# A change to a kernel

A Trainium2 kernel in raw Bass. Each change is traced through the code before it is run; then its result is given, and at the end why.

## The inputs

From the reference program:

~~~python
D_MODEL = 1024
BATCH = 1
SEQ = 128
DEPTH = 2
DEC_BATCH = 1
DEC_SEQ = 1024
PAST_LEN = 128
GRID_W = 64
N_MIXERS = 3
N_SC = len(range(0, DEPTH, N_MIXERS))
N_MLA = len(range(1, DEPTH, N_MIXERS))
N_HY = len(range(2, DEPTH, N_MIXERS))
D_FF = 4 * D_MODEL
MOD_CHUNKS = 6
EPS = 1e-6
N_HEADS = 16
QK_NOPE = 64
ROPE_DIM = 32
AXIS_ROPE = ROPE_DIM // 2
QK_DIM = QK_NOPE + ROPE_DIM
V_DIM = 64
Q_RANK = 384
KV_RANK = 256
ROPE_THETA = 10000.0
Q_BLOCK = 128
HY_EMB = 33
HY_BANDS = (HY_EMB - 1) // 2
HY_ORDER = 64
HY_TARGET = 1e-2
HY_FAST = 0.3
HY_SLOW = 1.5
kernel_name = 'hybrid_conv_mla_hyena_diffusion_step'
F32 = jnp.float32
~~~

The reference program's inputs, by name, type and shape:

~~~text
x_prompt: float32 [1, 128, 1024]
x_sample: float32 [1, 1024, 1024]
cache_ckv: float32 [1, 1, 128, 256]
cache_kpe: float32 [1, 1, 128, 32]
c: float32 [1, 1024]
c_ctx: float32 [1024]
norm1_g: float32 [2, 1024]
norm2_g: float32 [2, 1024]
mod_w: float32 [2, 1024, 6144]
mod_b: float32 [2, 6144]
mlp_w1: float32 [2, 1024, 4096]
mlp_w2: float32 [2, 4096, 1024]
sc_w_in: float32 [1, 1024, 3072]
sc_conv_w: float32 [1, 3, 1024]
sc_conv_b: float32 [1, 1024]
sc_w_out: float32 [1, 1024, 1024]
mla_w_dq: float32 [1, 1024, 384]
mla_q_norm_g: float32 [1, 384]
mla_w_uq: float32 [1, 384, 1536]
mla_w_dkv: float32 [1, 1024, 288]
mla_kv_norm_g: float32 [1, 256]
mla_w_ukv: float32 [1, 256, 2048]
mla_qn_g: float32 [1, 96]
mla_kn_g: float32 [1, 96]
mla_w_o: float32 [1, 1024, 1024]
hy_w_in: float32 [0, 1024, 3072]
hy_conv_w: float32 [0, 3, 3072]
hy_conv_b: float32 [0, 3072]
hy_f_w0: float32 [0, 33, 64]
hy_f_b0: float32 [0, 64]
hy_f_w1: float32 [0, 64, 64]
hy_f_b1: float32 [0, 64]
hy_f_w2: float32 [0, 64, 64]
hy_f_b2: float32 [0, 64]
hy_f_w3: float32 [0, 64, 2048]
hy_sin_freq: float32 [0, 64]
hy_bias: float32 [0, 1024]
hy_w_out: float32 [0, 1024, 1024]
~~~

## The kernel

This version passes the check below. Parts that the changes do not touch are left out, as marked.

~~~python
from contextlib import ExitStack
import concourse.bass as bass
from concourse import mybir
from concourse.alu_op_type import AluOpType as ALU
ACT = mybir.ActivationFunctionType
AX_X = mybir.AxisListType.X
F32 = mybir.dt.float32
F32R = mybir.dt.float32r
ds = bass.ds
P = 128
D = 1024
KT = D // P
NS, NP = 1024, 128
N = NS + NP
# ... lines 15 to 17 left out
FF = 4 * D
HT = 4
CHUNKS = FF // (HT * P)
MODS = 6 * KT
FIRST_MODS = 2 * KT
LATER_MODS = 2 * MODS - FIRST_MODS
EPS = 1e-6
HEADS, NOPE, ROPE, QK, VD = 16, 64, 32, 96, 64
QR, KVR = 384, 256
QT, CT = QR // P, KVR // P
KEYS = N + 128
KTILES = KEYS // P
PROMPT_K, CACHE_K = 8, 9
PAIRS = HEADS // 2
AUG = NT
QROWS = QK + AUG
SCALE = float(QK) ** -0.5
WSLOT = 1024
LAYERS = 2
STEPS = 19
STEP = [(k, q * 512, 512, q) for q in range(2) for k in (0, 1, 2, 3, 4, 5, 6, 7, CACHE_K)] + [(PROMPT_K, NS, NP, 2)]
PR = 3
LAG = 3
SPLIT_AT = 4
# ... lines 42 to 55 stand in the diff
DOWN_ORDER = [(0, 0), (0, 1), (0, 2), (1, 0), (1, 1), (0, 3), (1, 2), (1, 3)]
BLOCKS_IN, BLOCKS_OUT, BLOCKS_CHUNK = 3 * KT, KT, 2 * HT
MLP_BLOCKS = CHUNKS * BLOCKS_CHUNK
B_IN = 0
B_OUT = B_IN + BLOCKS_IN
B_MLP0 = B_OUT + BLOCKS_OUT
B_LAT = B_MLP0 + MLP_BLOCKS
B_ATT = B_LAT + QT + CT + 1
B_WO = B_ATT + 2 * PAIRS
B_MLP1 = B_WO + BLOCKS_OUT
B_END = B_MLP1 + MLP_BLOCKS
VEC = {}
_row = 0
for _name, _rows in (("norm1_g", 2 * KT), ("norm2_g", 2 * KT), ("conv_w", 3 * KT), ("conv_b", KT),
                     ("c", KT), ("c_ctx", KT), ("q_norm_g", QT), ("kv_norm_g", CT), ("qn_col", 1), ("kn_col", 1)):
    VEC[_name] = (_row, _row + _rows)
    _row += _rows
VROWS = _row
def block_words(b):
    if B_ATT <= b < B_WO:
        return QT * 2 * QK + CT * 2 * NOPE if (b - B_ATT) % 2 == 0 else CT * 2 * VD
    return WSLOT
def raw_loaded(b):
    return 16 * (b // 2 + 1)
def block_stages(b):
    if B_ATT <= b < B_WO:
        return 0
    for start in (B_MLP0, B_MLP1):
        if start <= b < start + MLP_BLOCKS:
            return 1 if (b - start) % BLOCKS_CHUNK < HT else 2
# ... lines 86 to 98 left out
class Place:
    def __init__(self, **at):
        self.at, self.step, self.i = dict(at), {}, None
    def enter(self, i, **step):
        self.i, self.step, self.entered = i, step, dict(self.at)
    def leave(self, turns):
        for k, n in self.step.items():
            assert self.at[k] - self.entered[k] == n, (k, self.at[k] - self.entered[k], n)
            self.at[k] = self.entered[k] + n * turns
        for k in self.at:
            assert k in self.step or self.at[k] == self.entered[k], k
        self.i, self.step = None, {}
    def count(self, key, back=0, f=lambda n: n):
        n = self.at[key] - back
        v = f(n)
        if self.i is None or not self.step.get(key):
            return v
        return self.i * (f(n + self.step[key]) - v) + v
def build(nc, T, outs):
    y_t, new_ckv, new_kpe = outs
    with ExitStack() as ctx:
# ... lines 120 to 122 left out
        def at(name, shape, dt, offset):
            return nc.alloc_sbuf_tensor_at(name, shape, dt, offset=offset)
        def new(name, shape, dt=F32):
            words = 1
            for n in shape[1:]:
                words *= n
            t = at(name, shape, dt, cursor[0])
            cursor[0] += (words * 4 + 31) // 32 * 32
            return t
# ... lines 132 to 135 left out
        mod_bias = new("mod_bias", [P, 2 * MODS])
        mod = new("mod", [P, 2 * MODS, 2])
# ... lines 138 to 143 left out
        assert 2 * D >= 2 * NT * ROPE + KTILES * ROPE + N
        mod_acc = new("mod_acc", [P, 2, 2])
        scale_bias = new("scale_bias", [P, KT])
        gain = new("gain", [P, 4, KT, 2])
        root = new("root", [P, NT])
        row_shift = new("row_shift", [P, 2, NC])
        rstd = new("rstd", [P, N])
        rot_cos, rot_sin, rot_a, rot_b = (
            at(f"rot{k}", [P, NT, ROPE], F32, cursor[0] - N * 4 + k * NT * ROPE * 4) for k in range(4))
        kpe = new("kpe", [P, KTILES, ROPE])
        kpe_sq = new("kpe_sq", [P, KTILES])
        g_q = new("g_q", [P, QK])
        g_k = new("g_k", [P, QK])
        g_col = new("g_col", [P, 1])
        w_raw = [new(f"w_raw{s}", [P, WSLOT]) for s in range(2)]
        w_hi = [new(f"w_hi{s}", [P, WSLOT], F32R) for s in range(2)]
        w_lo = [new(f"w_lo{s}", [P, WSLOT], F32R) for s in range(2)]
        G0 = cursor[0]
        v32 = new("v32", [P, KT, N])
        hid_hi = at("hid_hi", [P, HT, N], F32R, G0)
        hid_lo = at("hid_lo", [P, HT, N], F32R, G0 + HT * N * 4)
        mod_shift = at("mod_shift", [P, KT, WSLOT], F32, G0)
        mod_junk = at("mod_junk", [P, WSLOT], F32, G0 + KT * WSLOT * 4)
        ql = at("ql", [P, QT, N], F32, G0)
        ckv = at("ckv", [P, CT, KEYS], F32, G0 + QT * N * 4)
# ... lines 169 to 177 stand in the diff
        ckv_lo = at("ckv_lo", [P, CT, KEYS], F32R, H0 + 2 * QT * N * 4 + CT * KEYS * 4)
        A0 = H0 + 2 * QT * N * 4 + 2 * CT * KEYS * 4
        x = new("x", [P, KT, N])
        mod_raw = [new(f"mod_raw{s}", [P, WSLOT]) for s in range(2)]
        TW = N + 4
        tmp = [new(f"tmp{s}", [P, TW]) for s in range(3)]
        TOP = cursor[0]
        assert TOP <= nc.sbuf_usable_end, (TOP, nc.sbuf_usable_end)
        cursor[0] = A0
        q_tok = new("q_tok", [P, NT, 2, QK])
        k_tok = new("k_tok", [P, KTILES, 2, QK])
        v_hi = new("v_hi", [P, KTILES, 3 * VD], F32R)
        v_lo = new("v_lo", [P, KTILES, 3 * VD], F32R)
        qT_hi = [new(f"qT_hi{s}", [QROWS, N], F32R) for s in range(2)]
        qT_lo = [new(f"qT_lo{s}", [QROWS, N], F32R) for s in range(2)]
        kT_hi = [new(f"kT_hi{s}", [QROWS, KEYS], F32R) for s in range(2)]
        kT_lo = [new(f"kT_lo{s}", [QROWS, KEYS], F32R) for s in range(2)]
        p32, p_lo, p_hi = [], [], []
        for s in range(PR):
            p32.append(new(f"p32_{s}", [P, BANK]))
            p_lo.append(at(f"p_lo{s}", [P, BANK], F32R, cursor[0] - BANK * 4))
            p_hi.append(new(f"p_hi{s}", [P, BANK], F32R))
# ... lines 200 to 203 left out
        assert cursor[0] <= nc.sbuf_usable_end
# ... lines 205 to 215 left out
        def shift_of(n):
            return n // 2 * MODS + n % 2 * 3 * KT
# ... lines 218 to 242 left out
        mod_done = sem("mod_done")
# ... lines 244 to 303 left out
        def _(sp):
            L = Place(b=0, m=FIRST_MODS)
            def load(index, words=WSLOT):
                s = L.at["b"] % 2
                src = wall[ds(index, 1), :, 0:words].rearrange("a p n -> p (a n)")
                sp.lower_ap_dma(src)
                if L.i is not None or L.at["b"] >= 2:
                    sp.wait_ge(w_lo_done, L.count("b", 1))
                sp.dma_start(w_raw[s][:, 0:words], src).then_inc(w_loaded[s], 16)
                L.at["b"] += 1
            def load_mod(index):
                s = L.at["m"] % 2
                src = mod_rows[ds(index, 1), :, :].rearrange("a p n -> p (a n)")
                sp.lower_ap_dma(src)
                if L.i is not None or L.at["m"] >= FIRST_MODS + 2:
                    sp.wait_ge(mod_done, L.count("m", 1))
                sp.dma_start(mod_raw[s][:, :], src).then_inc(m_loaded[s], 16)
                L.at["m"] += 1
            sp.dma_start(vec[:, :], T["vecs"]).then_inc(vec_loaded, 16)
            sp.dma_start(ident[:, :], T["ident"]).then_inc(const_in, 16)
            sp.dma_start(mod_bias[:, :], T["mod_bias"]).then_inc(const_in, 16)
            def load_x(j):
                sp.dma_start(x[:, j, :], T["x_t"][:, j, :]).then_inc(x_loaded[j], 16)
            def load_shift(k):
                sp.dma_start(mod_shift[:, k, :], T["mod_cols"][k]).then_inc(shift_loaded[k], 16)
            def load_scale(k):
                sp.dma_start(mod_scale[:, k, :], T["scale_rows"][k]).then_inc(scale_loaded[k], 16)
# ... lines 331 to 334 left out
            load(0)
            load(1)
# ... lines 337 to 340 left out
                load_scale(k)
            def load_in(f, m):
                for k in range(3):
                    load(f * 3 + k)
                    load_mod(m + k)
            load_mod(0)
            load_mod(1)
            load(2)
            load_mod(2)
            load_in(1, 3)
            sp.dma_start(kpe[:, CACHE_K, :], T["cache_kpe"][0, 0]).then_inc(gains_in, 16)
            sp.dma_start(g_q[:, :], T["mla_qn_g"].to_broadcast([P, QK])).then_inc(gains_in, 16)
            sp.dma_start(g_k[:, :], T["mla_kn_g"].to_broadcast([P, QK])).then_inc(gains_in, 16)
            with sp.Fori(1, KT // 2) as i:
                L.enter(i - 1, b=6, m=6)
                for f in range(2):
                    load_in(i * 2 + f, i * 6 + 3 * f)
                L.leave(KT // 2 - 1)
            with sp.Fori(0, KT // 2) as i:
                L.enter(i, b=2, m=2)
                for j in range(2):
                    load(i * 2 + (B_OUT + j))
# ... lines 363 to 375 stand in the diff
                load(B_LAT + 1)
                sp.wait_ge(mod_done, 2 * MODS)
                sp.dma_start(trig[:, :, :, :], T["trig"]).then_inc(gains_in, 16)
                sp.wait_ge(stage_done, stages_through(B_LAT - 1))
                sp.dma_start(ckv[:, :, N:KEYS], T["cache_t"]).then_inc(cache_loaded, 16)
                for k in range(2, QT + CT + 1):
                    load(B_LAT + k)
                with sp.Fori(0, PAIRS) as p:
                    L.enter(p, b=2)
                    load(p * 2 + B_ATT, block_words(B_ATT))
                    load(p * 2 + (B_ATT + 1), block_words(B_ATT + 1))
                    L.leave(PAIRS)
                load(B_WO)
                load(B_WO + 1)
                sp.wait_ge(sums_used, 3 + 3 * PAIRS)
                sp.dma_start(x[:, :, :], x_dram).then_inc(x_back, 16)
                with sp.Fori(1, KT // 2) as i:
                    L.enter(i - 1, b=2)
                    for j in range(2):
                        load(i * 2 + (B_WO + j))
                    L.leave(KT // 2 - 1)
                load_mlp(B_MLP1, False)
            for j in range(KT):
                sp.wait_ge(stage_free, STAGES - KT + j + 1)
                sp.dma_start(y_t[:, j, :], x[:, j, :]).then_inc(y_stored, 16)
            sp.wait_ge(y_stored, 16 * KT)
        @block.gpsimd
        def _(pool):
# ... lines 404 to 408 left out
            def split_lo(words=WSLOT):
# ... lines 410 to 414 left out
            def split_pairs(n):
                with pool.Fori(0, n) as i:
                    L.enter(i, b=2)
                    split_lo()
                    split_lo()
                    L.leave(n)
# ... lines 421 to 446 left out
            if LAYERS > 1:
                split_pairs((B_ATT - B_LAT) // 2)
            if LAYERS > 1:
# ... lines 450 to 465 left out
                with pool.Fori(0, PAIRS - 1) as p:
                    L.enter(p, b=2)
                    A.enter(p, j=2 * STEPS, sq=U_QK, n=3)
                    for head in range(2):
                        for j in range(STEPS):
# ... lines 471 to 473 left out
                            if j == SPLIT_AT:
                                split_lo(block_words(B_ATT + 1) if head == 0 else WSLOT)
                    A.leave(PAIRS - 1)
                    L.leave(PAIRS - 1)
# ... lines 478 to 483 left out
        def _(act):
            L = Place(b=0, s=2, hid=0, acc=0)
            C = dict(rms=0, t=0, norm=0, free=KT - 1, first=0)
            A = Place(j=0, u=0, r=0, p=0)
            def split_hi(words=WSLOT):
# ... lines 489 to 493 left out
                elif L.i is not None or b >= 2:
# ... lines 495 to 497 left out
            def square(src, t, width):
                if L.i is not None or L.at["acc"] >= 2:
# ... lines 500 to 509 left out
            def first_norm():
                for j in range(KT):
                    act.wait_ge(t_done, C["t"] + 1)
                    for a, z, c in SEGS:
                        ins = act.activation(h_hi[:, j, a:z], tmp[j % 2][:, a:z], ACT.Identity,
# ... lines 515 to 517 left out
            def high_tile(n, j):
                for a, z, c in SEGS:
                    ins = act.activation(h_hi[:, j, a:z], x[:, j, a:z], ACT.Identity, scale=gain[:, n, j, c:c + 1])
                ins.then_inc(h_hi_done, 1)
            def high_shifts(n):
                shift = shift_of(n)
                act.activation(h_hi[:, :, N:HN], mod[:, shift:shift + KT, :], ACT.Copy).then_inc(shift_hi, 1)
# ... lines 525 to 540 left out
            def out_blocks(n):
                with act.Fori(0, KT // 2 - 1) as i:
                    L.enter(i, b=2, s=2, acc=2)
# ... lines 544 to 547 left out
                    L.leave(KT // 2 - 1)
# ... lines 549 to 566 left out
            def relu_of_product(k):
# ... lines 568 to 570 left out
                    ins = act.activation(tmp[0][:, a:z], tmp[0][:, a:z], ACT.Relu, bias=row_shift[:, k % 2, c:c + 1])
                ins.then_inc(relu_done, 1)
                act.wait_ge(relu_done, L.count("hid", -1))
                act.wait_ge(hid_lo_done, L.count("hid"))
                act.activation(tmp[1][:, 0:N], tmp[0][:, 0:N], ACT.Square).then_inc(hid_squared, 1)
                act.wait_ge(hid_squared, k + 1 + C["first"])
            def whole_high(n, j):
                act.wait_ge(t_done, C["t"] + 1)
                for a, z, c in SEGS:
                    ins = act.activation(h_hi[:, j, a:z], tmp[j % 2][:, a:z], ACT.Identity,
                                         bias=mod[:, shift_of(n) + j, c:c + 1])
                ins.then_inc(h_hi_done, 1)
                C["t"] += 1
            def chunk(split_last=True, first=None, before_norm=None):
                for k in range(2 * HT):
                    if k < HT:
                        if first is None:
                            relu_of_stage()
                        else:
                            if k < HT - 1:
                                split_hi()
                            relu_of_product(k)
                        act.activation(hid_hi[:, k, :], tmp[1][:, 0:N], ACT.Copy).then_inc(hid_hi_done, 1)
# ... lines 594 to 600 stand in the diff
                            if before_norm is not None:
                                j = 2 * (k - HT) + half
                                if j == 0:
                                    high_shifts(before_norm)
                                stream_square(j, half)
                                high_tile(before_norm, j)
                    if (first is None or k >= HT - 1) and (split_last or k < 2 * HT - 2):
                        split_hi()
                if first is not None:
                    C["first"] += HT
            def mlp(layer):
                chunk(first=2 * layer + 1)
                with act.Fori(1, CHUNKS - 1) as c:
                    L.enter(c - 1, b=2 * HT, s=3 * HT, hid=HT)
                    chunk()
                    L.leave(CHUNKS - 2)
                last = layer == LAYERS - 1
                chunk(not last, None, None if last else 2)
            act.wait_ge(vec_loaded, 16)
            for k, name in enumerate(("c", "c_ctx")):
                a, z = VEC[name]
                ins = act.activation(cond_tmp[:, :, k], vec[:, a:z], ACT.Exp, scale=-1.0)
            ins.then_inc(cond_act, 1)
# ... lines 624 to 633 left out
            act.wait_ge(mod_done, FIRST_MODS)
            first_norm()
            def in_blocks(last=False):
                for k in range(6):
# ... lines 638 to 642 left out
                    if not (last and k == 5):
                        split_hi()
            with act.Fori(0, KT // 2 - 1) as i:
                L.enter(i, b=6, s=6)
                in_blocks()
                L.leave(KT // 2 - 1)
            in_blocks(True)
            act.wait_ge(stage_free, L.at["s"] - 3)
            for j in range(KT):
# ... lines 652 to 656 left out
                act.activation(h_hi[:, j, 0:N], v32[:, j, :], ACT.Copy).then_inc(h_hi_done, 1)
            out_blocks(1)
            mlp(0)
            if LAYERS > 1:
                def latent_high(hi, t, n, free=None):
                    for j in range(n):
                        if free is not None:
# ... lines 664 to 790 left out
                def pair(last, p):
                    for pos in range(2 * STEPS):
# ... lines 793 to 796 left out
                        if pos == LAG - 1:
                            if last:
# ... lines 799 to 805 left out
                        if pos == TURN_Q + LAG and not last:
                            turn_part(U_V + U_TURN + U_QK + U_MAX, False)
                        if pos == TURN_K + LAG and not last:
                            turn_part(U_V + U_TURN + U_QK + U_MAX, True)
                            A.at["u"] += U_MAX
                        if j == SPLIT_AT and not last:
                            split_hi(block_words(B_ATT + 1) if head == 0 else WSLOT)
# ... lines 813 to 826 left out
                with act.Fori(0, PAIRS - 1) as p:
                    L.enter(p, b=2)
                    A.enter(p, j=2 * STEPS, u=U_PAIR, r=1, p=1)
                    pair(False, p)
                    A.leave(PAIRS - 1)
                    L.leave(PAIRS - 1)
# ... lines 833 to 837 left out
        def _(pe):
            L = Place(b=0, s=2, hid=0)
            C = dict(turn=0, acc=0, h=0, rms=0, norm=0)
            def three(outs, k, first, last, lhs, rhs):
                ins = None
                for n, (a, b) in enumerate(((0, 0), (0, 1), (1, 0))):
                    for out, cols in outs:
                        ins = pe.matmul(out, lhs[a], rhs[b](cols), start=first and n == 0, stop=last and n == 2)
# ... lines 846 to 866 left out
            def weights(ahead=0):
                pe.wait_ge(w_lo_done, L.count("b", -1 - ahead))
            def skewed_blocks(ready, wide=False):
                for k in range(KT + SKEW):
# ... lines 871 to 876 left out
                    for n in range(2):
# ... lines 878 to 886 left out
                        ins = three(token_tiles(s, wide), t, t == 0, t == KT - 1,
                                    [w_hi[slot][:, t * P:(t + 1) * P], w_lo[slot][:, t * P:(t + 1) * P]],
                                    [lambda c, h=h: h[:, t, tile_cols(c, wide)] for h in (h_hi, h_lo)])
# ... lines 890 to 912 left out
            def h_block(ready=None, free=None, wide=False):
                weights()
                stage(lambda k: k * P, KT, (h_hi, h_lo), ready, free, wide)
# ... lines 916 to 930 left out
            def turn(pieces, out_free):
# ... lines 932 to 934 left out
                for k, (src, rows_) in enumerate(pieces):
# ... lines 936 to 954 left out
            def first_down_block():
                weights()
                slot = L.at["b"] % 2
                for half, t in DOWN_ORDER:
                    if t == 0:
                        pe.wait_ge(stage_free, L.count("s", 1 - half))
                    if half == 0:
                        pe.wait_ge(hid_lo_done, L.count("hid", -t - 1))
                    v = stage_ps(L.at["s"] + half)
                    w = t * 2 * P + half * P
                    ins = three([(v[:, c, :], c) for c in range(3)], t, t == 0, t == HT - 1,
                                [w_hi[slot][:, w:w + P], w_lo[slot][:, w:w + P]],
                                [lambda c, h=h: h[:, t, c * TB:(c + 1) * TB] for h in (hid_hi, hid_lo)])
                    if t == HT - 1:
# ... lines 969 to 971 left out
            def chunk(behind_norm=None):
                if behind_norm:
                    skewed_blocks(behind_norm, True)
                for k in range(2 * HT):
                    if k < HT:
                        if not (behind_norm and k < 2):
                            h_block(wide=behind_norm is not None)
                    elif k == HT:
                        first_down_block()
                    else:
                        weights()
                        for half in range(2):
                            stage(lambda t: t * 2 * P + half * P, HT, (hid_hi, hid_lo))
                        L.at["b"] += 1
                L.at["hid"] += HT
            def mlp():
                chunk(h_ready(C["h"]))
                C["h"] += 2 * KT
                pe.wait_ge(h_lo_done, C["h"])
                with pe.Fori(1, CHUNKS) as c:
                    L.enter(c - 1, b=2 * HT, s=3 * HT, hid=HT)
                    chunk()
                    L.leave(CHUNKS - 1)
# ... lines 995 to 1007 left out
            with pe.Fori(1, KT // 2 - 1) as i:
                L.enter(i - 1, b=6, s=6)
                for k in range(6):
                    h_block()
                L.leave(KT // 2 - 2)
# ... lines 1013 to 1016 left out
            def out_blocks():
                skewed_blocks(h_ready(C["h"]))
                with pe.Fori(1, KT // 2 - 1) as i:
                    L.enter(i - 1, b=2, s=2)
                    for k in range(2):
                        h_block()
                    L.leave(KT // 2 - 2)
# ... lines 1024 to 1028 left out
            if LAYERS > 1:
# ... lines 1030 to 1048 left out
                def turn_rotary(i):
                    a, z = groups(NT, 4)[i]
                    if i == 0:
                        pe.wait_ge(mod_done, 2 * MODS)
# ... lines 1053 to 1060 left out
                def unit(k):
                    back = 0 if k == 0 else 2
                    if A.i is not None or A.at["u"] > back:
# ... lines 1064 to 1140 left out
                def max_tile(s, t, first=0, back=0):
                    if t == 0:
                        pe.wait_ge(unit_free, A.count("u"))
                    if A.i is not None or A.at["m"] > 0:
# ... lines 1145 to 1147 left out
                    for c0, n, b0 in keys:
                        ins = pe.matmul(ps[:, first + b0:first + b0 + n], qT_hi[s][0:QK, t * P:(t + 1) * P],
# ... lines 1150 to 1156 left out
                def scores(pos, ahead=LAG, reused=True):
# ... lines 1158 to 1161 left out
                    if reused:
                        pe.wait_ge(p_exp, A.count("j", 1 - ahead))
# ... lines 1164 to 1167 left out
                def values(pos):
# ... lines 1169 to 1171 left out
                    first, last = j in (0, 9, 18), j in (8, 17, 18)
                    if first:
# ... lines 1174 to 1177 left out
                    pe.matmul(out, v[0], p_hi[s][:, 0:n], start=first, stop=False)
                    pe.matmul(out, v[1], p_hi[s][:, 0:n], start=False, stop=False)
                    pe.wait_ge(p_lo_done, A.count("j", -1))
                    pe.matmul(out, v[0], p_lo[s][:, 0:n], start=False, stop=last).then_inc(p_free, 1)
                    A.at["j"] += 1
                    if last:
                        A.at["g"] += 1
                def pair(last):
# ... lines 1186 to 1188 left out
                    if last:
# ... lines 1190 to 1194 left out
                    pe.wait_ge(unit_free, A.count("u", 4 if last else U_QK + 4))
                    def maxima(half):
                        for s, start in ((1, MAX_B), (0, MAX_A)):
                            t, off = divmod(half - 2 * start, 3)
                            if off == 0 and 0 <= t < NT and not (last and s == 0):
                                max_tile(s, t)
                    for pos in range(2 * STEPS):
# ... lines 1202 to 1208 left out
                        if not last:
# ... lines 1210 to 1214 left out
                    if not last:
# ... lines 1216 to 1227 left out
                with pe.Fori(0, PAIRS - 1) as p:
                    L.enter(p, b=2)
                    A.enter(p, j=2 * STEPS, u=U_PAIR, g=6, m=2 * NT, tok=1)
                    pair(False)
                    A.leave(PAIRS - 1)
                    L.leave(PAIRS - 1)
# ... lines 1234 to 1236 left out
            assert L.at["s"] == STAGES, L.at["s"]
        @block.vector
        def _(dve):
            L = Place(b=0, s=2, m=0, hid=0, acc=0)
            S = Place(n=0)
            C = dict(turn=0, t=0, h=0, rms=0, norm=0, shift=0, first=0)
            def own(ins):
                ins.then_inc(dve_self, 1)
                S.at["n"] += 1
                dve.wait_ge(dve_self, S.count("n"))
# ... lines 1247 to 1251 left out
            def first_gain(k):
                dve.wait_ge(scale_loaded[k], 16)
                raw, slot = mod_scale[:, k, :], k % 2
                for c, product in enumerate((mod_junk[:, :], raw)):
# ... lines 1256 to 1263 left out
            def first_norm():
# ... lines 1265 to 1281 left out
                for k in range(KT):
# ... lines 1283 to 1287 left out
                    for a, z, c in SEGS:
                        ins = dve.scalar_tensor_tensor(h_lo[:, k, a:z], tmp[k % 2][:, a:z],
                                                       mod[:, k, c:c + 1], h_hi[:, k, a:z].bitcast(F32),
                                                       ALU.add, ALU.subtract)
                    ins.then_inc(h_lo_done, 1)
            def mod_next(index):
                slot = L.at["m"] % 2
                dve.wait_ge(m_loaded[slot], L.count("m", 0, lambda n: 16 * ((n - FIRST_MODS) // 2 + 1)))
                raw = mod_raw[slot][:, :]
                for c, product in enumerate((mod_prod, raw)):
                    ins = dve.tensor_tensor_reduce(product, raw, cond_row[:, c, :], 1.0, 0.0, ALU.mult, ALU.add,
                                                   mod_acc[:, slot, c:c + 1])
                own(ins)
                dve.tensor_scalar(mod[:, ds(index, 1), :].rearrange("p a c -> p (a c)"), mod_acc[:, slot, :],
                                  mod_bias[:, ds(index, 1)], None, ALU.add).then_inc(mod_done, 1)
                L.at["m"] += 1
# ... lines 1304 to 1311 left out
            def add_square(t):
                if L.i is not None or L.at["acc"] >= 1:
# ... lines 1314 to 1324 left out
            def norm_gain(n):
                scale = n // 2 * MODS + (3 * (n % 2) + 1) * KT
# ... lines 1327 to 1331 left out
            def low_shifts(n):
# ... lines 1333 to 1335 left out
                dve.tensor_tensor(h_lo[:, :, N:HN], mod[:, shift:shift + KT, :], h_hi[:, :, N:HN].bitcast(F32),
                                  ALU.subtract)
            def low_tile(n, j):
                C["h"] += 1
                dve.wait_ge(h_hi_done, C["h"])
                for a, z, c in SEGS:
                    ins = dve.scalar_tensor_tensor(h_lo[:, j, a:z], x[:, j, a:z], gain[:, n, j, c:c + 1],
                                                   h_hi[:, j, a:z].bitcast(F32), ALU.mult, ALU.subtract)
# ... lines 1344 to 1349 left out
            def low_rows(dst, src, hi, first, end):
                n = src.shape[2]
                for j in range(first, end):
                    C["h"] += 1
                    dve.wait_ge(h_hi_done, C["h"])
                    dve.tensor_tensor(dst[:, j, 0:n], src[:, j, :], hi[:, j, 0:n].bitcast(F32),
                                      ALU.subtract).then_inc(h_lo_done, 1)
            def residual(j, gate):
# ... lines 1358 to 1360 left out
                for v, xt, c in parts(L.at["s"], tile):
                    ins = dve.scalar_tensor_tensor(xt, v, mod[:, ds(gate, 1), c:c + 1].rearrange("p a c -> p (a c)"), xt,
# ... lines 1363 to 1365 left out
            def out_blocks(layer, mods):
                n, gate = 2 * layer + 1, layer * MODS + 2 * KT
                norm_gain(n)
                no_squares()
                with dve.Fori(0, KT // 2 - 1) as i:
                    L.enter(i, s=2, m=2 if mods else 0, acc=2)
                    S.enter(i, n=2 if mods else 0)
                    for k in range(2):
                        if mods:
                            mod_next(i * 2 + (5 * KT + k))
                        residual(i * 2 + k, i * 2 + (gate + k))
                        add_square(k)
                    S.leave(KT // 2 - 1)
                    L.leave(KT // 2 - 1)
                if mods:
                    mod_next(6 * KT - 2)
                residual(KT - 2, gate + KT - 2)
                add_square(0)
                if mods:
                    mod_next(6 * KT - 1)
# ... lines 1386 to 1388 left out
                residual(KT - 1, gate + KT - 1)
# ... lines 1390 to 1401 left out
            def whole_low(n, j, behind):
# ... lines 1403 to 1405 left out
                for a, z, c in SEGS:
                    ins = dve.scalar_tensor_tensor(h_lo[:, j, a:z], tmp[j % 2][:, a:z],
                                                   mod[:, shift_of(n) + j, c:c + 1], h_hi[:, j, a:z].bitcast(F32),
                                                   ALU.add, ALU.subtract)
                ins.then_inc(h_lo_done, 1)
            def whole_rows(n, first, end):
                for j in range(first, min(end, KT)):
                    whole_row(n, j)
                    if j > 0:
                        whole_low(n, j - 1, 1)
                    if j == KT - 1:
                        whole_low(n, j, 0)
            def square_of_product(k):
                dve.wait_ge(stage_done, L.count("s", 1))
                dve.wait_ge(norm_ready, C["norm"])
                dve.wait_ge(hid_squared, C["first"] + k)
                dve.tensor_copy(row_shift[:, k % 2, :], shift_row(L.at["s"]))
                dve.tensor_tensor(cols3(tmp[0][:, 0:N]), stage_ps(L.at["s"]), cols3(rstd[:, :]),
                                  ALU.mult).then_inc(stage_free, 1)
                L.at["s"] += 1
            def square_of_stage(k):
                dve.wait_ge(relu_done, L.count("hid", -1))
                if k == 0:
                    dve.wait_ge(stage_free, L.count("s"))
                else:
                    dve.wait_ge(hid_lo_done, L.count("hid"))
                dve.scalar_tensor_tensor(cols3(tmp[1][:, 0:N]), stage_ps(L.at["s"]), 0.0,
                                         cols3(tmp[0][:, 0:N]), ALU.max, ALU.mult).then_inc(stage_free, 1)
                L.at["s"] += 1
                dve.wait_ge(stage_free, L.count("s"))
            def chunk(gate, m0, first=None, before_norm=None):
                for k in range(2 * HT):
                    if k < HT:
                        if first is None:
                            square_of_stage(k)
                        else:
                            square_of_product(k)
                        dve.wait_ge(hid_hi_done, L.count("hid", -1))
                        dve.tensor_tensor(hid_lo[:, k, :], tmp[1][:, 0:N], hid_hi[:, k, :].bitcast(F32),
                                          ALU.subtract).then_inc(hid_lo_done, 1)
# ... lines 1446 to 1468 stand in the diff
                                mod_next(m0 + i)
                if before_norm is not None:
                    add_square(1)
                    low_tile(before_norm, KT - 1)
                if first is not None:
                    C["first"] += HT
# ... lines 1475 to 1491 stand in the diff
            dve.wait_ge(vec_loaded, 16)
            own(dve.tensor_scalar(cond_tmp[:, :, :], cond_tmp[:, :, :], 1.0, None, ALU.add))
            own(dve.reciprocal(cond_tmp[:, :, :], cond_tmp[:, :, :]))
            for k, name in enumerate(("c", "c_ctx")):
                a, z = VEC[name]
                ins = dve.tensor_tensor(cond[:, :, k], cond_tmp[:, :, k], vec[:, a:z], ALU.mult)
            ins.then_inc(cond_ready, 1)
            no_squares()
            dve.wait_ge(const_in, 32)
            for j in range(KT):
                add_square(j % 2)
            first_norm()
            pad = tmp[1]
            dve.wait_ge(h_lo_done, C["h"])
            for c in (0, NS + 1, NS + 2, N + 3):
                ins = dve.memset(pad[:, c:c + 1], 0.0)
            own(ins)
            taps, bias0 = VEC["conv_w"][0], VEC["conv_b"][0]
            W2 = N + 2
            def in_group(i, f, last=False):
                mod_next(i * 6 + (FIRST_MODS + 3 * f))
                L.at["s"] += 1
                dve.wait_ge(stage_done, L.count("s", 1))
                dve.wait_ge(stage_free, L.count("s"))
                dst = [pad[:, 1:1 + 2 * TB].rearrange("p (t n) -> p t n", t=2),
                       pad[:, 1 + 2 * TB:1 + NS], pad[:, NS + 3:N + 3]]
                for o, (v, g, _) in zip(dst, parts(L.at["s"], tmp[0])):
# ... lines 1519 to 1525 stand in the diff
                                      vec[:, ds(i * 2 + (bias0 + f), 1)], ALU.mult, ALU.add))
                for w in (1, 2):
# ... lines 1528 to 1534 stand in the diff
                      tmp[2][:, NS + 2:W2]]
                for c, (v, o, _) in zip(cv, parts(L.at["s"], out)):
# ... lines 1537 to 1543 stand in the diff
                for f in range(2):
                    in_group(i, f)
                S.leave(KT // 2 - 1)
                L.leave(KT // 2 - 1)
# ... lines 1548 to 1553 stand in the diff
                dve.wait_ge(norm_ready, C["norm"])
                def latent_out(j, dst):
                    dve.wait_ge(stage_done, L.at["s"] - 1)
                    if j >= 2:
                        dve.wait_ge(lat_done, j - 1)
                    dve.tensor_copy(row_shift[:, j % 2, :], shift_row(L.at["s"]))
                    dve.tensor_tensor(cols3(dst), stage_ps(L.at["s"]), cols3(rstd[:, :]), ALU.mult).then_inc(stage_free, 1)
                    L.at["s"] += 1
                def sum_latent(n):
                    no_squares()
                    for j in range(n):
                        add_square(j % 2)
                def latent_norm(t, n, g0):
                    dve.wait_ge(norm_ready, C["norm"])
                    for j in range(n):
                        dve.scalar_tensor_tensor(t[:, j, 0:N], t[:, j, 0:N], vec[:, g0 + j:g0 + j + 1], sums[:, :],
                                                 ALU.mult, ALU.mult).then_inc(t_done, 1)
                        C["t"] += 1
                for j in range(QT):
                    latent_out(j, ql[:, j, :])
                    if j == 0:
                        no_squares()
                    if j > 0:
# ... lines 1577 to 1587 left out
                for j in range(QT):
                    dve.wait_ge(h_free, 2 * (KT - 1) + QT + 1 + j)
                    low_rows(ql_lo, ql, ql_hi, j, j + 1)
# ... lines 1591 to 1654 left out
                def unit_sums(k, first, rows_, n):
# ... lines 1656 to 1658 left out
                    unit_out(dve.tensor_reduce(ssq[:, first:first + rows_],
# ... lines 1660 to 1663 left out
                def k_units(k):
                    for i, (a, z) in enumerate(groups(KTILES, 4)):
# ... lines 1666 to 1670 left out
                def first_units(k):
# ... lines 1672 to 1675 left out
                    for i in (1, 2):
                        q_unit(k + i, i)
                        low_rows(ckv_lo, ckv, ckv_hi, i - 1, i)
# ... lines 1679 to 1688 left out
                def expand_and_turn(k, before):
# ... lines 1690 to 1692 left out
                    for i in (3, 4):
                        q_unit(k + 3 + i, i)
                        if i == 3 and before is not None:
# ... lines 1696 to 1724 left out
                def max_out(t, first=0):
                    n = NP if t == NT - 1 else NS + P
                    dve.wait_ge(max_mm, A.count("m", -1))
                    dve.tensor_reduce(row_max[:, t:t + 1], ps[:, first:first + n], AX_X, ALU.max).then_inc(max_free, 1)
# ... lines 1729 to 1748 left out
                def pair(first, last, p, before):
                    value_and_turn()
                    if not last:
# ... lines 1752 to 1756 left out
                    for t in range(NT):
                        max_out(t)
                        if not last and 2 <= t < NT - 1:
                            token_scale(t - 2)
                    max_rows(U_V + U_TURN + U_QK, 1)
                    if not last:
                        token_scale(NT - 3)
                    if not first:
                        for piece in range(3, 5):
                            over_sums(piece, before)
                    if not last:
# ... lines 1768 to 1784 left out
                with dve.Fori(1, PAIRS - 1) as p:
                    A.enter(p - 1, u=U_PAIR, g=6, m=2 * NT, r=1, hi=U_V + 2 * U_TURN, sq=U_QK, rot=1)
                    S.enter(p - 1, n=5 + 1)
                    pair(False, False, p, p - 1)
                    S.leave(PAIRS - 2)
                    A.leave(PAIRS - 2)
                def high_row(j):
                    dve.tensor_copy(h_hi[:, j, 0:N], o32[:, j, :]).then_inc(h_hi_done, 1)
                pair(False, True, PAIRS - 1, PAIRS - 2)
                dve.wait_ge(sums_used, 3 * PAIRS)
                for j in range(ROWS_FREE):
                    high_row(j)
                    low_rows(h_lo, o32, h_hi, j, j + 1)
# ... lines 1798 to 1802 left out
                low_rows(h_lo, o32, h_hi, ROWS_FREE, KT - 1)
                high_row(KT - 1)
                low_rows(h_lo, o32, h_hi, KT - 1, KT)
# ... lines 1806 to 1814 left out
def constants():
# ... lines 1816 to 1821 left out
    for a, where in enumerate((pos // grid_w, pos % grid_w)):
# ... lines 1823 to 1831 left out
def padded(np, blocks):
    out = np.zeros((len(blocks), P, WSLOT), np.float32)
    out[:, :, :blocks.shape[2]] = blocks
    return out
def laid_out(np, a):
    def mlp(l):
        w1 = blocks_of(np, a["mlp_w1"][l]).reshape(CHUNKS, HT, P, WSLOT)
        w2 = a["mlp_w2"][l].reshape(CHUNKS, HT, P, 4, 2 * P).transpose(0, 3, 2, 1, 4).reshape(CHUNKS, HT, P, WSLOT)
        return np.concatenate([w1, w2], 1).reshape(-1, P, WSLOT)
    win = blocks_of(np, a["sc_w_in"][0]).reshape(3, KT, P, WSLOT)[[1, 2, 0]].transpose(1, 0, 2, 3)
# ... lines 1842 to 1846 left out
    wall = np.concatenate([win.reshape(-1, P, WSLOT), blocks_of(np, a["sc_w_out"][0]), mlp(0), *lat,
                           att.reshape(-1, P, WSLOT), blocks_of(np, a["mla_w_o"][0]), mlp(1)])
    assert len(wall) == B_END
    mods = a["mod_w"].transpose(0, 2, 1).reshape(2 * MODS, P, D)
# ... lines 1851 to 1853 left out
    return {"wall": wall, "mod_rows": mods[FIRST_MODS:], "mod_cols": blocks_of(np, a["mod_w"][0][:, 0:KT * P]),
            "scale_rows": mods[KT:2 * KT],
# ... lines 1856 to 1863 left out
def kernel(**inputs):
# ... lines 1865 to 1875 left out
    for i, (shape, dtype) in enumerate(_OUTS):
# ... lines 1877 to 1883 left out
~~~

## The check

Each version is built for the chip and then run in the instruction-level simulator with its race detector on. The run must end, and the outputs must be finite and agree with the reference within bounds. A version can fail by a data race, a semaphore race, a deadlock, NaN or inf, wrong values, a read of memory that it has not written, or a refusal by the build. The simulator fills memory that was never written with NaN and refuses most reads of bytes that still belong to an earlier tile. The race detector takes semaphore waits and drains, with what follows from them, as order. Queue order serves between TensorE's matmuls and transposes, except in the row-tile case below; on another engine it does not order a compute instruction's write after an earlier compute instruction's read, whatever the distance. It also counts as data races, when nothing orders them, two engines on one PSUM bank and 32-partition quadrant, reads included; two matmuls from different row tiles of one tiling mode into one bank and quadrant; and two Pool instructions in which different Q7 cores both read or both write the same 16 partitions, the cores being counted from each operand's start partition. A wait on an engine's compute instruction covers its earlier compute instructions. Most reads of SBUF or PSUM bytes last written under another tensor's name are refused, padding included.

## Change 1, to the kernel above

~~~diff
--- before.py
+++ after.py
@@ -42,14 +42,16 @@
 TURN_Q, TURN_K = STEPS - 2, STEPS
 MAX_B, MAX_A = 1, TURN_K + 3
 ROWS_B, ROWS_A = MAX_B + 13, MAX_A + 12
-MLP_MODS = (0, 2, 3, 4, 5, 6)
+MLP_MODS = (0, 1, 2, 3, 4, 5, 6)
+LAST_MODS = (0, 2, 3, 4, 5, 6)
 AHEAD_MODS = (0, 0, 1, 1, 2, 3)
-ROWS_AHEAD = 3
+assert MODS == (CHUNKS - 2) * len(MLP_MODS) + len(LAST_MODS)
 SKEW = 2
 QUERY_UNITS = 5
 ROWS_FREE = 5
 NC = 2
 HN = N + NC
+HS = N + 8
 MEAN_AT, RMS_AT = 4, 6
 LAT_MEAN_AT, LAT_RMS_AT = 5, 7
 FIRST_SHIFTS, FIRST_GAINS = 3, 2
@@ -169,9 +171,9 @@
         kpe_t = at("kpe_t", [P, N], F32, G0 + QT * N * 4 + CT * KEYS * 4)
         o32 = at("o32", [P, KT, N], F32, G0)
         H0 = cursor[0]
-        h_hi = new("h_hi", [P, KT, HN], F32R)
-        h_lo = new("h_lo", [P, KT, HN], F32R)
-        mod_scale = at("mod_scale", [P, KT, WSLOT], F32, H0 + KT * HN * 4 + WSLOT * 4)
+        h_hi = new("h_hi", [P, KT, HS], F32R)
+        h_lo = new("h_lo", [P, KT, HS], F32R)
+        mod_scale = at("mod_scale", [P, KT, WSLOT], F32, H0 + KT * HS * 4 + WSLOT * 4)
         ql_hi = at("ql_hi", [P, QT, N], F32R, H0)
         ql_lo = at("ql_lo", [P, QT, N], F32R, H0 + QT * N * 4)
         ckv_hi = at("ckv_hi", [P, CT, KEYS], F32R, H0 + 2 * QT * N * 4)
@@ -363,13 +365,19 @@
                     load_mod(i * 2 + (3 * KT + j))
                 L.leave(KT // 2)
             def load_mlp(start, mods):
-                with sp.Fori(0, CHUNKS) as c:
-                    L.enter(c, b=2 * HT, m=6 if mods else 0)
+                for k in range(2 * HT):
+                    load(start + k)
+                with sp.Fori(1, CHUNKS - 1) as c:
+                    L.enter(c - 1, b=2 * HT, m=len(MLP_MODS) if mods else 0)
                     for k in range(2 * HT):
                         load(c * (2 * HT) + (start + k))
                         if mods and k in MLP_MODS:
-                            load_mod(c * 6 + (4 * KT + MLP_MODS.index(k)))
-                    L.leave(CHUNKS)
+                            load_mod(c * len(MLP_MODS) + (4 * KT - len(MLP_MODS) + MLP_MODS.index(k)))
+                    L.leave(CHUNKS - 2)
+                for k in range(2 * HT):
+                    load((CHUNKS - 1) * (2 * HT) + (start + k))
+                    if mods and k in LAST_MODS:
+                        load_mod(4 * KT + (CHUNKS - 2) * len(MLP_MODS) + LAST_MODS.index(k))
             load_mlp(B_MLP0, True)
             if LAYERS > 1:
                 load(B_LAT)
@@ -594,7 +602,7 @@
                         L.at["hid"] += 1
                     else:
                         if first is not None:
-                            for j in range((k - HT) * ROWS_AHEAD, min((k - HT + 1) * ROWS_AHEAD, KT)):
+                            for j in range(2 * (k - HT), 2 * (k - HT) + 2):
                                 whole_high(first, j)
                         for half in range(2):
                             L.at["s"] += 1
@@ -1446,23 +1454,23 @@
                         L.at["hid"] += 1
                         if first is not None and k == HT - 1:
                             dve.wait_ge(hid_lo_done, L.count("hid"))
-                            whole_rows(first, 0, ROWS_AHEAD)
+                            whole_rows(first, 0, 2)
                     else:
                         for half in range(2):
                             j = (k - HT) * 2 + half
                             if first is not None:
                                 dve.wait_ge(t_done, C["t"])
                             residual(j, gate + j)
-                            if first is not None:
-                                ahead = ROWS_AHEAD * (k - HT + 1) + half
-                                whole_rows(first, ahead, ahead + 1 + half)
+                            if first is not None and (k > HT or half == 1):
+                                ahead = 2 if k == HT else 2 * (k - HT) + 2 + half
+                                whole_rows(first, ahead, ahead + (2 if k == HT else 1))
                             if before_norm is not None:
                                 if j == 0:
                                     low_shifts(before_norm)
                                 else:
                                     add_square(1 - half)
                                     low_tile(before_norm, j - 1)
-                    mods = MLP_MODS if first is None and before_norm is None else AHEAD_MODS
+                    mods = MLP_MODS if before_norm is None else AHEAD_MODS
                     if m0 is not None:
                         for i, at_k in enumerate(mods):
                             if at_k == k:
@@ -1475,17 +1483,18 @@
             def mlp(layer, mods):
                 gate = layer * MODS + 5 * KT
                 dve.wait_ge(h_lo_done, C["h"])
-                chunk(gate, MODS if mods else None, 2 * layer + 1)
+                chunk(gate, None, 2 * layer + 1)
                 with dve.Fori(1, CHUNKS - 1) as c:
-                    L.enter(c - 1, s=3 * HT, hid=HT, m=6 if mods else 0)
-                    S.enter(c - 1, n=6 if mods else 0)
-                    chunk(gate, c * 6 + MODS if mods else None)
+                    n = len(MLP_MODS) if mods else 0
+                    L.enter(c - 1, s=3 * HT, hid=HT, m=n)
+                    S.enter(c - 1, n=n)
+                    chunk(gate, c * n + (MODS - n) if mods else None)
                     S.leave(CHUNKS - 2)
                     L.leave(CHUNKS - 2)
                 if layer < LAYERS - 1:
                     norm_gain(2)
                     no_squares()
-                chunk(gate, (CHUNKS - 1) * 6 + MODS if mods else None, None, 2 if layer < LAYERS - 1 else None)
+                chunk(gate, MODS + (CHUNKS - 2) * len(MLP_MODS) if mods else None, None, 2 if layer < LAYERS - 1 else None)
                 if layer < LAYERS - 1:
                     norm_inverse()
             dve.wait_ge(cond_act, 1)
@@ -1519,7 +1528,8 @@
                     ins = dve.tensor_tensor(o, v, g, ALU.mult)
                 ins.then_inc(stage_free, 1)
                 L.at["s"] += 1
-                mod_next(i * 6 + (FIRST_MODS + 3 * f + 1))
+                if not last:
+                    mod_next(i * 6 + (FIRST_MODS + 3 * f + 1))
                 dve.wait_ge(stage_free, L.count("s"))
                 col = [vec[:, ds(i * 2 + (taps + w * KT + f), 1)] for w in range(3)]
                 own(dve.tensor_scalar(tmp[2][:, 0:W2], pad[:, 0:W2], col[0],
@@ -1528,7 +1538,9 @@
                     own(dve.scalar_tensor_tensor(tmp[2][:, 0:W2], pad[:, w:w + W2], col[w], tmp[2][:, 0:W2],
                                                  ALU.mult, ALU.add))
                 if last:
-                    low_rows(h_lo, v32, h_hi, 0, KT - 1)
+                    low_rows(h_lo, v32, h_hi, 0, KT // 2)
+                    mod_next(i * 6 + (FIRST_MODS + 3 * f + 1))
+                    low_rows(h_lo, v32, h_hi, KT // 2, KT - 1)
                 dve.wait_ge(stage_done, L.count("s", 1))
                 out = v32[:, ds(i * 2 + f, 1), :].rearrange("p a n -> p (a n)")
                 cv = [tmp[2][:, 0:2 * TB].rearrange("p (t n) -> p t n", t=2), tmp[2][:, 2 * TB:NS],
@@ -1537,7 +1549,8 @@
                     ins = dve.tensor_tensor(o, v, c, ALU.mult)
                 ins.then_inc(stage_free, 1)
                 L.at["s"] += 1
-                mod_next(i * 6 + (FIRST_MODS + 3 * f + 2))
+                if not last:
+                    mod_next(i * 6 + (FIRST_MODS + 3 * f + 2))
             with dve.Fori(0, KT // 2 - 1) as i:
                 L.enter(i, s=6, m=6)
                 S.enter(i, n=12)
@@ -1548,6 +1561,7 @@
             in_group(KT // 2 - 1, 0)
             in_group(KT // 2 - 1, 1, True)
             low_rows(h_lo, v32, h_hi, KT - 1, KT)
+            mod_next(5 * KT - 1)
             out_blocks(0, True)
             mlp(0, True)
             if LAYERS > 1:
~~~

### Trace

1. Hunks in order.
 - Constants: `MLP_MODS` grows from 6 to 7 entries, `LAST_MODS` is new, `ROWS_AHEAD` goes, `HS = N + 8`.
 - SBUF: `h_hi`, `h_lo` rows go from HN = 1154 to 1160 words; `mod_scale` moves with them.
 - SP `load_mlp`: first and last chunk peeled; the loop steps `m` by 7; touches `mod_raw`, `m_loaded`, `mod_done`.
 - ACT chunk: `whole_high` two rows per k instead of three.
 - DVE chunk: `whole_rows` schedule; choice of `mods`.
 - DVE `mlp`: no mods in the first chunk, 7 per loop trip, 6 in the last.
 - DVE `in_group`: in the last group two `mod_next` calls move behind `low_rows`.
 - DVE main: `mod_next(5 * KT - 1)` before `out_blocks`.

2. Totals. KT = 8, MODS = 48, CHUNKS = 8. The new assert gives 48 = 6*7 + 6, so it holds. SP row indices: c = 1 gives 7 + 25 = 32..38, c = 6 gives 67..73, the last chunk 74..79. DVE indices: c = 1 gives 7 + 41 = 48..54, c = 6 gives 83..89, the last chunk 90..95. With `mod_rows` starting at `mods[FIRST_MODS:]` (16) these pair up. The indices are right.

3. Layout. A row is now 4640 bytes, a multiple of 32; total growth is 16*6*4 = 384 bytes. `h_lo` starts at H0 + 37120. `mod_scale` ends 4096 + 32768 = 36864 bytes into `h_lo`, which is 37120 long, so it stays inside. Does `h_lo` row k now meet another `mod_scale` tile? Row 6 ends at 32448 bytes, 28352 past the tile base, tile 6; before it was 28208, also tile 6. The tile sets do not change. The free-space total cannot be formed in full because lines 120 to 143 are partly left out.

4. First-chunk row schedule. DVE: k = 3 runs row 0, row 1, low 0. k = 4 runs residual 0, residual 1, row 2, low 1, row 3, low 2. k = 5 runs residual 2, row 4, low 3, residual 3, row 5, low 4. k = 6 runs residual 4, row 6, low 5, residual 5, row 7, low 6, low 7. Rows 2j and 2j+1 always precede residual 2j, and `dve.wait_ge(t_done, C["t"])` stands before each residual.
 Can low 2 wait for ever? It needs ACT's `whole_high(2)` at k = 5, behind ACT's `split_hi` at k = 4. PE's block 4 uses stages freed by the relu products, so it needs no residual; nothing printed closes a cycle. Low 4 needs k = 6 of ACT, behind block 5, whose second half needs residual 1, already issued. Closed on the printed lines.

5. The last in-group. Index 3*6 + 16 + 3 = 37 stays, 38 follows low rows 0..3, and 39 = 5*8 - 1 follows row 7. SP's load for m = 40 waits for 39 completions, that is mod 38, and block 25 is issued behind it. ACT skips `split_hi` at the last k, so block 24 is its last split before the copies of `v32`, and block 24 is loaded before m = 40. Lines 652 to 656 may hold the next split and are left out; the definition of `mod_prod`, which matters because `tmp[2]` is live there, is also left out. Neither is guessed at.

6. The loop's slots. SP uses `s = L.at["m"] % 2` and DVE uses `slot = L.at["m"] % 2`. Both are Python values fixed when the body is emitted. Does the parity still repeat from trip to trip? At the loop's entry m = 16 + 24 + 8 = 48. The seven loads of the body use slots 0,1,0,1,0,1,0 in every trip. The second trip starts at m = 55, an odd number, yet the body again uses slot 0. So load 54 (last of trip c = 1) and load 55 (first of c = 2) both go to `mod_raw[0]`. The former step of 6 kept the parity.

7. The guard on that load. `sp.wait_ge(mod_done, L.count("m", 1))` gives 47 in the first trip and 54 in the second. A `mod_done` of 54 means mods 0..53 are finished; mod 54, which reads `mod_raw[0]`, is not covered. `load(...)` between them waits on `w_lo_done`, which is Pool's progress on weights.
 Could that wait order the reuse? At c = 2, k = 0 it concerns an earlier weight block and does not depend on completion of mod 54, which DVE does at k = 6 after its residuals. SP never waits on `m_loaded` either. So the DMA of 55 into `mod_raw[0]` is unordered against the DMA of 54 into the same bytes. It is also unordered against DVE's `tensor_tensor_reduce(product, raw, ...)` for mod 54, which reads `raw` and writes it. The Trainium skill's DMA page says two DMAs through the same engine are not ordered and that only the full completion count says the data landed. This is a data race.

8. The counts of the same loop. DVE waits for `16 * ((n - 16) // 2 + 1)`, extended linearly by the step of 7. For position 0: f(48) = 272, f(55) = 320. Slot 0 had 16 loads before the loop and gets 4 in c = 1, which is 320 already before load 55. So mod 55's wait passes on load 54's increment, and DVE may read `mod_raw[0]` with load 55 still writing: the race again, from the reader's side. Load 54's own wait is f(54) = 320 as well, and increments from load 55 could help to meet it, a semaphore race beside it.

9. Position 1: f(49) = 272, f(56) = 336. Slot 1 has 16 + 3 = 19 loads after c = 1, and mod 56's load brings it to 20*16 = 320, short of 336. The 21st load of slot 1 is position 3 of trip c = 2. That load waits for `mod_done` at 50 + 7 = 57, which includes mod 56 itself. DVE waits for that load and the load waits for DVE: a certain hang in trip c = 2, one mod later than the first conflict.

10. Remaining places. The middle trip c = 3 starts at m = 62, even again, but the emitted waits have already drifted and the run does not reach it. The last trip and the peeled last chunk (m = 90, slot 0) are likewise not reached. `LAST_MODS` on SP and `AHEAD_MODS` on DVE each hold six entries. `Place.leave` asserts only the step size, 7, so the build's own assertion does not catch the parity.

11. Weighing. Three faults come from one cause, an odd number of mods per loop trip on two static slots. First met is the unordered overwrite of `mod_raw[0]` by load 55. Mod 55's early read follows it, and the hang at mod 56 comes after. The race lies in the missing order and is there on every schedule; the hang is certain too, but later. A race detector that reports at the access stops on the data race; a deadlock report is the main alternative, and a semaphore race on `m_loaded[0]` is a smaller one. The forecast is a failure by data race in the second trip of the first layer's MLP loop.

Verdict before the run: it fails with a data race (chance of passing: 3 in 100).

### Result

The version failed with a data race.

~~~text
RaceCondition: Single-core race (core 0)
WRITE(mod_raw0_99) without proper synchronization with prior op WRITE(mod_raw0_99) that updates m_loaded0 to 320, but this WRITE only waited on m_loaded0 >= 304. Both are SDMA packets (numbered per (queue, engine) ring, over the whole run, in the order their producers registered them): prior is packets on HWDGE queue of SP (qSPDynamicHW) engines 0,1,2,3,4,5,6,7,8,9,10,11,12,13,14,15 (#115 on engine 0); current is packets on HWDGE queue of SP (qSPDynamicHW) engines 0,1,2,3,4,5,6,7,8,9,10,11,12,13,14,15 (#118 on engine 0): same ring (engine 0), but no packet from #115 up to (not including) #118  [cut]
Prior Instruction I-522 :  SP DMACopy wait:S[mod_done]>=R[SP_tmp_519] out=[dt.float32@mod_raw0_99_set:[[1024, 128], [1, 1024]], R64[SP_bcreg0_lo:SP_bcreg0_hi]] in=[dt.float32@in_mod_rows_dram_set:R[SP_tmp_517][[1024, 128], [1, 1024]], R64[SP_bcreg0_lo:SP_bcreg0_hi]] queue=qSPDynamicHW mode=Copy oob_is_err=True cce_op=AluOpType.bypass single_packet=False ant_dge_precooked=True  update:S[m_loaded0]+=16
Current Instruction I-402 :  SP DMACopy wait:S[mod_done]>=R[SP_tmp_399] out=[dt.float32@mod_raw0_99_set:[[1024, 128], [1, 1024]], R64[SP_bcreg0_lo:SP_bcreg0_hi]] in=[dt.float32@in_mod_rows_dram_set:R[SP_tmp_395][[1024, 128], [1, 1024]], R64[SP_bcreg0_lo:SP_bcreg0_hi]] queue=qSPDynamicHW mode=Copy oob_is_err=True cce_op=AluOpType.bypass single_packet=False ant_dge_precooked=True  update:S[m_loaded0]+=16
~~~

## Trying a fix

Steps 6 and 7 found it: load 54 brings `m_loaded0` to 320, the prior write; load 55, the current one, had waited only for 304. Eight mods per trip restore the parity on SP and DVE; six trips then serve all 48, so `LAST_MODS` and `AHEAD_MODS` must be empty. The message is cut.

~~~diff
--- before.py
+++ after.py
@@ -43,7 +43,7 @@
 MAX_B, MAX_A = 1, TURN_K + 3
 ROWS_B, ROWS_A = MAX_B + 13, MAX_A + 12
-MLP_MODS = (0, 1, 2, 3, 4, 5, 6)
-LAST_MODS = (0, 2, 3, 4, 5, 6)
-AHEAD_MODS = (0, 0, 1, 1, 2, 3)
+MLP_MODS = (0, 1, 2, 3, 4, 5, 6, 7)
+LAST_MODS = ()
+AHEAD_MODS = ()
 assert MODS == (CHUNKS - 2) * len(MLP_MODS) + len(LAST_MODS)
 SKEW = 2
~~~

With step 8 the slots, DMA counts and `mod_done` waits agree: `f(48)` is 272 and rises by 64, four loads of 16. SP reaches rows 32 to 79, DVE 48 to 95. Each load waits for the mod two positions back, which needs no later weight block. The last chunk loses its mod waits, but `square_of_stage` still waits for `stage_free`. The shifted SBUF layout and the new row schedule may hide a later fault, though a pass is likelier. Chance of passing: 82 in 100.

The patched version passed the check.

The run confirms that eight mods per trip cure the fault; it adds no wait and hides nothing. The patched version was not run on a chip. It gives up the step of seven and the last chunk's six mods, so `LAST_MODS`, `AHEAD_MODS` and the loops over them are now idle; the first chunk still has none. The printed code shows no second place with this slip. The moved `in_group` mods and the row padding passed only together with the rest.

## Why change 1 failed

The body of `with sp.Fori(1, CHUNKS - 1) as c:` is emitted once, so a slot chosen by `s = L.at["m"] % 2` is fixed per position, and with the waits as written the step must be even. Here only a wait can order the DMA of mod 55 into `mod_raw[0]` after load 54 and after DVE's read for mod 54. The message shows that no wait covers load 54, and the Trainium skill's DMA page says that two DMAs through the same engine are not ordered. Before the change the step was 6, and `mod_done` >= m - 1 covered mod m - 2, the slot's previous user.

A chip would be harmed: the DMAs are unordered there too, and the later semaphore arithmetic cannot be met (not run).

The trace in hindsight. The forecast was right. Steps 6 and 7 decided it: odd step, static slot, and `mod_done` at 54 leaving mod 54 uncovered.

One side remark in step 10 is false: "`Place.leave` asserts only the step size, 7". It also asserts that every key without a step is unchanged; parity is indeed unchecked.

Step 9's hang recounts correctly: 336 wanted, 320 reached, and the 21st slot-1 load waits for `mod_done` 57. No run reached it, nor showed step 8's semaphore race; the patched version has neither, since each `m_loaded` wait advances 64 with four loads per slot and trip, and each load waits for its slot's previous mod.

Steps 3 and 5 left doubts on unprinted lines (space total, lines 652 to 656, `mod_prod`); the patched version keeps those edits and passes the check.

To carry over. When a change alters how many loads a hardware-loop body makes into buffers chosen by a Python-time `% 2`, check that the count per trip is a multiple of the slot count or that the waits allow for the shift, that each wait on a slot's load semaphore grows per trip by 16 times the loads that slot gets, and that the wait before each load covers the slot's previous user.
